# A change to a kernel

A Trainium2 kernel in Tile. Each change is traced through the code before it is run; then its result is given, and at the end why.

## The inputs

From the reference program:

~~~python
D_MODEL = 1024
BATCH = 1
SEQ = 512
DEPTH = 1
HEAD_DIM = 64
ROPE_THETA = 500000.0
ROT_DIM = HEAD_DIM // 4
Q_BLOCK = 128
NEG_INF = -1e30
DIFF_HEADS = 4
DIFF_QK_DIM = HEAD_DIM
DIFF_V_DIM = 2 * HEAD_DIM
MLA_HEADS = 8
MLA_Q_RANK = 384
MLA_KV_RANK = 256
MLA_NOPE_DIM = 64
MLA_ROPE_DIM = 32
MLA_V_DIM = 64
DIL_PATTERNS = ((128, 1), (512, 4), (2048, 16))
DIL_GROUPS = len(DIL_PATTERNS)
DIL_HEADS = 4
DIL_QK_DIM = HEAD_DIM
DIL_V_DIM = 2 * HEAD_DIM
BRANCH_A = DIFF_HEADS * DIFF_V_DIM
BRANCH_B = MLA_HEADS * MLA_V_DIM
BRANCH_C = DIL_HEADS * DIL_V_DIM
N_BRANCHES = 3
IN_SIZES = (DIFF_HEADS * 2 * DIFF_QK_DIM, DIFF_HEADS * 2 * DIFF_QK_DIM, DIFF_HEADS * DIFF_V_DIM,
            MLA_Q_RANK, MLA_KV_RANK, MLA_ROPE_DIM,
            DIL_GROUPS * DIL_HEADS * DIL_QK_DIM, DIL_GROUPS * DIL_HEADS * DIL_QK_DIM,
            DIL_GROUPS * DIL_HEADS * DIL_V_DIM,
            N_BRANCHES * D_MODEL)
IN_WIDTH = int(sum(IN_SIZES))
N_EXPERTS = 16
TOP_K = 2
~~~

The reference program's inputs, by name, type and shape:

~~~text
x: float32 [1, 512, 1024]
positions: int32 [1, 512]
ln_in_g: float32 [1024]
ln_in_b: float32 [1024]
w_in: float32 [1, 1024, 8352]
b_gate: float32 [1, 3072]
lam_q1: float32 [1, 64]
lam_k1: float32 [1, 64]
lam_q2: float32 [1, 64]
lam_k2: float32 [1, 64]
diff_norm_g: float32 [1, 128]
mla_q_norm_g: float32 [1, 384]
mla_kv_norm_g: float32 [1, 256]
w_mla_qb: float32 [1, 384, 768]
w_mla_kvb: float32 [1, 256, 1024]
w_branch_a: float32 [1, 512, 1024]
w_branch_b: float32 [1, 512, 1024]
w_branch_c: float32 [1, 512, 1024]
w_out: float32 [1, 1024, 1024]
ln1_g: float32 [1, 1024]
ln1_b: float32 [1, 1024]
router_w: float32 [1024, 16]
router_bias: float32 [16]
w_exp_gate: float32 [1, 16, 1024, 256]
w_exp_up: float32 [1, 16, 1024, 256]
w_exp_down: float32 [1, 16, 256, 1024]
w_sh_gate: float32 [1, 1024, 256]
w_sh_up: float32 [1, 1024, 256]
w_sh_down: float32 [1, 256, 1024]
ln2_g: float32 [1, 1024]
ln2_b: float32 [1, 1024]
~~~

## The kernel

This version passes the check below. Parts that the changes do not touch are left out, as marked.

~~~python
import itertools
import math
from contextlib import ExitStack
import concourse.bass as bass
import concourse.tile as tile
from concourse import mybir
from concourse._compat import with_exitstack
import concourse._compat as _compat
def _warn_once_fixed(msg, *args, **kwargs):
    pass
_compat.warn_once_per_call_stack = _warn_once_fixed
_compat.log.warn_once_per_call_stack = _warn_once_fixed
# ... lines 13 to 18 left out
FR = mybir.dt.float32r
# ... lines 20 to 22 left out
OP = mybir.AluOpType
# ... lines 24 to 27 left out
S = 512
NT = 4
KB = 8
NE = 16
NEAR = 13, 13, 14, 14
NF, NL = max(NEAR), 16 - min(NEAR)
CAP = 128
ALPHA = 2.0 ** 0.25
LAM_INIT = 0.8 - 0.6 * math.exp(-0.0)
WCH = 2048
NEG = -1e30
# ... lines 39 to 49 stand in the diff
E0 = 4
TAIL = ("F C00 x0 H C01 x1 C10 a00 y0 y1 z01 C20 C21 C11 t00 t01 a01 z00 z10 B00 B01 S0 a10 B10 s03 a11 s09 C31 t20 z11 B11 C30 N01 S1 t10 t11 s13 a20 z20 B20 N00 m00 p00 z21 s19 B21 a21 t21 z30 m01 p01 N10 N11 S2 t30 a30 m10 t31 d0 p10 z31 s23 a31 m11 B30 s29 N20 N21 B31 p11 d1 S3 m20 U31 m21 p20 s39 U30 p21 d2 V30 e30 V31 e31")
AFTER = {0: "o2 i2", 2: "D1", 4: "D2", 6: "D3"}
def AHEAD(e):
    return [e + 3] if e < E0 else [e + 3, e + 4] if e == E0 else [e + 4]
class Recorder:
    def __init__(self, engine, ops):
        self.engine, self.ops = engine, ops
    def __getattr__(self, name):
        return lambda *a, **k: self.ops.append(lambda: getattr(self.engine, name)(*a, **k))
class Body:
# ... lines 61 to 74 left out
    def recip_sqrt_steps(self, pool, v, eps, n, exp=False):
# ... lines 76 to 80 left out
        if exp:
            nc.scalar.activation(y, ve, AF.Ln)
            nc.scalar.activation(y, y, AF.Exp, scale=-0.5)
# ... lines 84 to 95 left out
    def mm3(self, out, lh, ll, rh, rl, start, stop):
        nc = self.nc
        nc.tensor.matmul(out, lh, rh, start=start, stop=False)
        nc.tensor.matmul(out, lh, rl, start=False, stop=False)
        nc.tensor.matmul(out, ll, rh, start=False, stop=stop)
    def slot_tile(self, kind):
        n = self.wn[kind]
        self.wn[kind] = (n + 1) % sum(b[kind] for _, *b in self.wps)
        for pool, *b in self.wps:
            if n < b[kind]:
                return pool.tile([128, self.wlen], FR if kind in (1, 2) else F32, name=f"w{kind}", bufs=b[kind])
            n -= b[kind]
    def wpools(self, wlen, *pools):
        self.wlen, self.wps, self.wn = wlen, list(pools), [0, 0, 0, 0]
    def wstart(self, src, n, kind=0):
        raw = self.slot_tile(kind)
        self.nc.sync.dma_start(raw[:, :n], src)
        return raw
    def wsplit(self, raw, n, steps=1, eng=None):
        hi, lo = self.slot_tile(1), self.slot_tile(2)
        for i in range(0, n, n // steps):
            cs = slice(i, i + n // steps)
            self.split(hi[:, cs], lo[:, cs], raw[:, cs], eng)
        return hi, lo
    def wload(self, src, n):
        return self.wsplit(self.wstart(src, n), n)
    def split(self, hi, lo, src, eng=None):
        nc = self.nc
        nc.scalar.activation(hi, src, AF.Copy)
        (eng or nc.vector).tensor_sub(lo, src, hi.bitcast(F32))
    def evac(self, out, src, scale=None):
        self.alt ^= 1
        if self.alt:
            self.nc.scalar.activation(out, src, AF.Copy, scale=1.0 if scale is None else scale)
        elif scale is not None:
            self.nc.vector.tensor_scalar(out, src, scale, None, op0=OP.mult)
        else:
            self.nc.vector.tensor_copy(out, src)
    def mm_bank(self):
        return self.ps.tile([128, 512], F32, name="mm", bufs=2)
    def tr_bank(self):
        return self.ps.tile([128, 512], F32, name="tr", bufs=2)
    def sc_bank(self):
        return self.ps.tile([128, 512], F32, name="sc", bufs=2)
    def pv_bank(self):
        return self.ps.tile([128, 512], F32, name="pv", bufs=1)
    def pools(self):
        tc, ctx = self.tc, self.ctx
        self.cp = ctx.enter_context(tc.tile_pool(name="consts", bufs=1))
        self.ps = ctx.enter_context(tc.tile_pool(name="psum", bufs=1, space=PSUM))
        self.dp = ctx.enter_context(tc.tile_pool(name="dram", bufs=1, space=DRAM))
    def consts(self):
        nc, cp = self.nc, self.cp
        self.jp = cp.tile([128, 128], I32, name="jp")
# ... lines 150 to 157 stand in the diff
        return t
    def loads(self):
        self.pos = self.cp.tile([128, NT], I32, name="pos")
        self.nc.sync.dma_start(self.pos, self.a["positions"])
        self.inv = self.cols("inv_freq", 24, self.a["inv_freq"].to_broadcast([128, 24]))
    def loads2(self):
# ... lines 164 to 167 left out
        self.lam = self.t0.tile([128, 4, 64], F32, name="lam")
        self.nc.sync.dma_start(self.lam, self.a["lam"].to_broadcast([128, 256]))
    def rope_tables(self):
        nc, cp = self.nc, self.cp
        W = 24
        v = ROPE(nc)
        posf = cp.tile([128, NT], F32, name="posf")
# ... lines 175 to 177 left out
        for n in ("ang", "k", "kh", "kl", "t", "u", "cos", "sin"):
            f[n] = (cp if n in ("cos", "sin") else self.t0).tile([128, NT, W], F32, name="rp_" + n)
        sh = [128, NT, W]
        v.tensor_tensor(f["ang"], posf[:, :, None].to_broadcast(sh), inv[:, None, :].to_broadcast(sh), op=OP.mult)
        def rnd(out, src, scale):
            v.tensor_scalar(out, src, scale, None, op0=OP.mult)
# ... lines 184 to 191 left out
        for bits in (9, 21, 33):
            c = math.floor(rest * 2.0 ** bits) / 2.0 ** bits
            parts.append(c)
            rest -= c
        parts.append(rest)
# ... lines 197 to 202 left out
    def rope_sin(self):
        nc, f = self.nc, self.rope_f
        v = nc.vector
        PI = 3.1415925
        v.tensor_scalar(f["ang"], f["ang"], PI, -PI, op0=OP.min, op1=OP.max)
        v.tensor_scalar(f["t"], f["ang"], -1.0, None, op0=OP.mult)
        v.tensor_tensor(f["t"], f["t"], f["ang"], op=OP.max)
        v.tensor_scalar(f["t"], f["t"], -1.0, math.pi / 2, op0=OP.mult, op1=OP.add)
# ... lines 211 to 216 stand in the diff
        mk = cp.tile([128, 9, 128], BF, name="mk")
        ta = self.t0.tile([128, 128], F32, name="mk_a")
        tb = self.t0.tile([128, 128], F32, name="mk_b")
        def band(out, lo, hi):
            nc.vector.tensor_scalar(ta, dm, float(lo), None, op0=OP.is_lt)
            nc.vector.tensor_scalar(tb, dm, float(hi), None, op0=OP.is_gt)
# ... lines 223 to 232 left out
        ki = self.t0.tile([128, 128], I32, name="mk_i")
# ... lines 234 to 236 left out
    def vectors(self):
        nc, cp, lam = self.nc, self.cp, self.lam
        nc.vector.tensor_scalar(self.hbg, self.hbg, 0.5, None, op0=OP.mult)
        nc.vector.tensor_scalar(self.dng, self.dng, 1.0 - LAM_INIT, None, op0=OP.mult)
        pr = self.t0.tile([128, 2, 64], F32, name="lam_p")
        nc.vector.tensor_mul(pr, lam[:, 0:4:2, :], lam[:, 1:4:2, :])
        sm = cp.tile([128, 2], F32, name="lam_s")
        nc.vector.reduce_sum(sm, pr, axis=AX.X)
        nc.scalar.activation(sm, sm, AF.Exp)
        self.nlam = cp.tile([128, 1], F32, name="nlam")
        nc.vector.tensor_sub(self.nlam, sm[:, 1:2], sm[:, 0:1])
        nc.vector.tensor_scalar(self.nlam, self.nlam, -LAM_INIT, None, op0=OP.add)
        self.ones = cp.tile([128, 128], F32, name="ones")
        nc.vector.memset(self.ones, 1.0 / 128)
        self.eps6 = cp.tile([128, 1], F32, name="eps6")
        nc.vector.memset(self.eps6, 1e-6)
    def to_T(self, x, c, hi, lo):
        nc = self.nc
        for g in range(2):
            p = self.tr_bank()
            for k in range(4):
                kb = 4 * g + k
                nc.tensor.transpose(p[:, k * 128:(k + 1) * 128], x[:, kb * 128:(kb + 1) * 128], self.idf)
            sl = slice(c * 128, (c + 1) * 128)
            pv = p.rearrange("p (a b) -> p a b", a=4)
            self.split(hi[:, 4 * g:4 * g + 4, sl], lo[:, 4 * g:4 * g + 4, sl], pv)
    def ln_in(self):
        nc, tc, a = self.nc, self.tc, self.a
        self.xctx = ExitStack()
        xp = self.xctx.enter_context(tc.tile_pool(name="xnT", bufs=1, side="right", reuse_waits="tile"))
        self.xh = xp.tile([128, KB, S], FR, name="xh")
        self.xl = xp.tile([128, KB, S], FR, name="xl")
        self.octx = ExitStack()
        self.op = self.octx.enter_context(tc.tile_pool(name="outs", bufs=1, side="right", reuse_waits="tile"))
        self.wp = self.octx.enter_context(tc.tile_pool(name="w", bufs=2, side="right", reuse_waits="tile"))
        self.wpools(1024, (self.wp, 2, 3, 3, 0))
        self.qp = self.octx.enter_context(tc.tile_pool(name="qf", bufs=1, side="right", reuse_waits="tile"))
        self.xn_dram = self.dp.tile([NT, 128, D], F32, name="xn_dram")
        with tc.tile_pool(name="ln0", bufs=1) as self.l0, tc.tile_pool(name="gb0", bufs=1, side="right") as self.g0:
            self.start = {}
            with tc.manual_schedule(), tc.high_priority():
                for s in START.split():
                    self.start_step(s[0], *[int(i) for i in s[1:]])
            self.residual(RES, NT)
    def residual(self, first, last):
        for c in range(first, last):
            for g in range(2):
                if f"a{c}{g}" not in START.lower():
                    self.start_step("A", c, g)
                    self.start_step("B", c, g)
                self.nc.sync.dma_start(self.xn_dram[c][:, g * 512:(g + 1) * 512], self.start["x", c][g])
    def start_step(self, t, c, g=0):
        nc, v, a, lp, d = self.nc, self.nc.vector, self.a, self.l0, self.start
        sl, ks = slice(c * 128, (c + 1) * 128), slice(4 * g, 4 * g + 4)
# ... lines 291 to 297 stand in the diff
                nc.sync.dma_start(d["x", c][i], a["x"].rearrange("(i c) d -> c i d", c=NT)[c][:, i * 512:(i + 1) * 512])
        elif t == "G":
            d["gc"] = lp.tile([128, 2, KB], F32, name="gc")
            nc.scalar.dma_start(d["gc"], a["ln_in_c"].rearrange("p (a b) -> p a b", a=2))
        elif t == "g":
            if c == 0:
                d["gb"] = self.g0.tile([128, 2, D], F32, name="gb")
            for i in range(2):
# ... lines 306 to 312 stand in the diff
        elif t in "vV":
            (v if t == "v" else nc.gpsimd).tensor_sub(d["w", c][1], d["W", c], d["w", c][0].bitcast(F32))
            d["w", c] = [w.rearrange("p (k n) -> p k n", k=4) for w in d["w", c]]
        elif t == "s":
            d["st", c], d["mv", c] = small("st", 12).rearrange("p (a b) -> p a b", a=2), small("mv", 2)
# ... lines 318 to 331 left out
        elif t == "n":
            xs = d["x", c][g]
            nc.scalar.activation(xs, xs, AF.Identity, scale=d["rs", c], bias=d["nm", c])
        elif t == "t":
            d["p", c, g] = (self.sc_bank if c % 2 else self.tr_bank)()
            for k in range(4):
                nc.tensor.transpose(d["p", c, g][:, k * 128:(k + 1) * 128], d["x", c][g][:, k * 128:(k + 1) * 128], self.idf)
        elif t in "uU":
            u = d["u", c, g] = lp.tile([128, 4, 128], F32, name="u", bufs=4)
            p = d["p", c, g].rearrange("p (a b) -> p a b", a=4)
            for k in range(4):
                sc, b = [d["gc"][:, i, 4 * g + k:4 * g + k + 1] for i in range(2)]
                if t == "u":
                    nc.scalar.activation(u[:, k], p[:, k], AF.Identity, scale=sc, bias=b)
                else:
                    v.tensor_scalar(u[:, k], p[:, k], sc, b, op0=OP.mult, op1=OP.add)
        elif t == "h":
            if ("u", c, g) not in d:
                d["u", c, g] = d["p", c, g].rearrange("p (a b) -> p a b", a=4)
            nc.scalar.activation(self.xh[:, ks, sl], d["u", c, g], AF.Copy)
        elif t in "lL":
            (v if t == "l" else nc.gpsimd).tensor_sub(self.xl[:, ks, sl], d["u", c, g], self.xh[:, ks, sl].bitcast(F32))
        elif t in "aA":
            xs = d["x", c][g]
            (v if t == "a" else nc.gpsimd).tensor_mul(xs, xs, d["gb"][:, 0, g * 512:(g + 1) * 512])
        elif t in "bB":
            xs = d["x", c][g]
            (v if t == "b" else nc.gpsimd).tensor_add(xs, xs, d["gb"][:, 1, g * 512:(g + 1) * 512])
        elif t == "m":
            p = d["m", c // 2] = d.get(("m", c // 2)) or self.mm_bank()
            p = p.rearrange("p (c n) -> p c n", c=2)
            for k in range(4):
                kb = 4 * g + k
# ... lines 365 to 376 stand in the diff
        n = 4 * ncols
        W = [[t[:, :n].rearrange("p (k n) -> p k n", k=4) for t in self.wload(src[:, i * n:(i + 1) * n], n)]
             for i in range(2)]
        for c2 in range(2):
            p = self.mm_bank().rearrange("p (c n) -> p c n", c=2)
            for l in range(2):
                c = 2 * c2 + l
                for kb in range(KB):
                    sl = slice(c * 128, (c + 1) * 128)
                    self.mm3(p[:, l, :ncols], self.xh[:, kb, sl], self.xl[:, kb, sl], W[kb // 4][0][:, kb % 4, :],
                             W[kb // 4][1][:, kb % 4, :], kb == 0, kb == KB - 1)
            use(c2, p[:, :, :ncols])
    def rope(self, q, nh, off, half, coff):
        g = self.nc.gpsimd
        sh = [128, NT, nh, half]
        cs = self.cos[:, :, None, coff:coff + half].to_broadcast(sh)
        sn = self.sin[:, :, None, coff:coff + half].to_broadcast(sh)
        x1 = q[:, :, :, off:off + half]
        x2 = q[:, :, :, off + half:off + 2 * half]
        t = [self.qp.tile([128, 128], F32, name=f"rt{i}", bufs=1)[:, :NT * nh * half]
             .rearrange("p (c h d) -> p c h d", c=NT, h=nh) for i in range(4)]
        g.tensor_tensor(t[0], x1, cs, op=OP.mult)
        g.tensor_tensor(t[1], x2, sn, op=OP.mult)
        g.tensor_tensor(t[2], x2, cs, op=OP.mult)
        g.tensor_tensor(t[3], x1, sn, op=OP.mult)
        g.tensor_tensor(x1, t[0], t[1], op=OP.subtract)
        g.tensor_tensor(x2, t[2], t[3], op=OP.add)
# ... lines 404 to 454 stand in the diff
        nc.scalar.activation(out, src, AF.Exp, bias=nmax, scale=scale, accum_out=sm)
        nc.vector.reciprocal(rsum, sm)
    def pt_tiles(self):
        return (self.ap.tile([128, 1536], FR, name="pth", bufs=2), self.ap.tile([128, 1536], FR, name="ptl", bufs=2))
    def p_T(self, e, l, pth, ptl):
        nc = self.nc
        p = self.tr_bank()
        for kb in range(NT):
            nc.tensor.transpose(p[:, kb * 128:(kb + 1) * 128], e[:, kb * 128:(kb + 1) * 128], self.idf)
        hv = pth[:, :1024].rearrange("p (k n) -> p k n", k=NT)[:, :, l * 128:(l + 1) * 128]
# ... lines 465 to 486 stand in the diff
                self.latent_norm()
            elif t == "T":
                self.latent_T()
            elif t == "Q":
# ... lines 491 to 499 stand in the diff
            pth, ptl = self.pt_tiles()
            for l in range(2):
                qt = 2 * half + l
# ... lines 503 to 512 stand in the diff
                    nc.vector.tensor_scalar(nm, mx, -0.125, None, op0=OP.mult)
                    e = self.E()[:, :S]
                    self.softmax_exp(sc, e, nm, 0.125, rs[:, m:m + 1])
                    es.append(e)
                r2 = self.small(1, "r2")
                nc.vector.tensor_mul(r2, rs[:, 1:2], self.nlam)
                nc.vector.tensor_scalar(es[1], es[1], r2, None, op0=OP.mult)
                nc.vector.scalar_tensor_tensor(es[0], es[0], rs[:, 0:1], es[1], op0=OP.mult, op1=OP.add)
                self.p_T(es[0], l, pth, ptl)
            hv = pth[:, :1024].rearrange("p (k n) -> p k n", k=NT)
            lv = ptl[:, :1024].rearrange("p (k n) -> p k n", k=NT)
            for kb in range(NT):
                self.mm3(pv[:, half * 256:(half + 1) * 256], V[:, 0, kb, :], V[:, 1, kb, :], hv[:, kb, :], lv[:, kb, :],
                         kb == 0, kb == NT - 1)
        o = self.E()[:, :S]
        nc.scalar.activation(o, pv, AF.Copy)
        sq = self.E()[:, :S]
        nc.gpsimd.tensor_mul(sq, o, o)
        ms = self.tr_bank()
        nc.tensor.matmul(ms, self.ones, sq, start=True, stop=True)
        nc.scalar.activation(sq, ms, AF.Ln, bias=self.eps6)
        nc.scalar.activation(sq, sq, AF.Exp, scale=-0.5)
        nc.vector.scalar_tensor_tensor(o, o, self.dng, sq, op0=OP.mult, op1=OP.mult)
        nc.gpsimd.dma_start(self.out_dram[h], o)
    def latent_proj(self, i):
# ... lines 538 to 544 stand in the diff
        else:
            t = self.ckv = self.qf()
        def use(c2, p):
            cs = slice(2 * c2, 2 * c2 + 2)
            self.evac(t[:, cs], p[:, :, :t.shape[2]])
            if i == 1:
# ... lines 551 to 558 stand in the diff
    def latent_norm(self):
        nc = self.nc
        ss = self.ss
        nc.vector.tensor_add(ss[:, 0], ss[:, 0], ss[:, 2])
        self.lrs = self.recip_sqrt(self.ap, ss[:, 0:2].rearrange("p a b -> p (a b)"), 1e-6, 2 * NT, True)
    def latent_T(self):
        nc = self.nc
        self.lat = []
        for b in range(5):
            src, o = ((self.cq, 0), (self.cq, 1), (self.cq2, 0), (self.ckv, 0), (self.ckv, 1))[b]
            g = self.qng[:, b:b + 1] if b < 3 else self.kng[:, b - 3:b - 2]
            p = self.mm_bank()
            for c in range(NT):
                nc.tensor.transpose(p[:, c * 128:(c + 1) * 128], src[:, c, o * 128:(o + 1) * 128], self.idf)
            hi, lo = self.T(), self.T()
            if b in DT:
                nc.vector.tensor_scalar(hi, p, g, None, op0=OP.mult)
            else:
                nc.scalar.activation(hi, p, AF.Copy, scale=g)
            nc.vector.scalar_tensor_tensor(lo, p, g, hi.bitcast(F32), op0=OP.mult, op1=OP.subtract)
            self.lat.append((hi, lo))
    def b_proj(self, pr):
# ... lines 581 to 583 left out
        qw = [w[:, :576].rearrange("p (k n) -> p k n", k=3) for w in self.wload(src[:, :576], 576)]
        kw = [w[:, :512].rearrange("p (k n) -> p k n", k=2) for w in self.wload(src[:, 576:1088], 512)]
        qf, kf = [self.qf()[:, :, :192]
                  .rearrange("p c (h d) -> p c h d", h=2) for _ in range(2)]
        V = self.V()
        Vv = [V[:, i].rearrange("p c (a b) -> p c a b", a=2) for i in range(2)]
        for c in range(NT):
            sl = slice(c * 128, (c + 1) * 128)
            p = self.mm_bank()
            for k in range(3):
                self.mm3(p[:, :192], lat[k][0][:, sl], lat[k][1][:, sl], qw[0][:, k, :], qw[1][:, k, :], k == 0, k == 2)
            for k in range(2):
                self.mm3(p[:, 192:448], lat[3 + k][0][:, sl], lat[3 + k][1][:, sl], kw[0][:, k, :], kw[1][:, k, :],
                         k == 0, k == 1)
            rq, rk = [self.lrs[:, NT * i + c:NT * i + c + 1] for i in range(2)]
            self.evac(qf[:, c], p[:, :192].rearrange("p (h d) -> p h d", h=2), rq)
            kvp = p[:, 192:448].rearrange("p (a h d) -> p a h d", a=2, h=2)
            self.evac(kf[:, c, :, 0:64], kvp[:, 0], rk)
            for i in range(2):
                hi, lo = Vv[i][:, c, 0, :], Vv[i][:, c, 1, :]
                nc.scalar.activation(hi, kvp[:, 1, i, :], AF.Copy, scale=rk)
                nc.vector.scalar_tensor_tensor(lo, kvp[:, 1, i, :], rk, hi.bitcast(F32), op0=OP.mult, op1=OP.subtract)
            nc.gpsimd.tensor_copy(kf[:, c, :, 64:96], self.kr[:, c, None, :].to_broadcast([128, 2, 32]))
        self.rope(qf, 2, 64, 16, 8)
        return qf, kf, V
    def attn_b(self, pr, i, prj):
        nc = self.nc
        qf, kf, V = prj
        scale = 96 ** -0.5
        qk = []
        for src in (qf, kf):
            p = self.mm_bank()
            for c in range(NT):
                nc.tensor.transpose(p[:96, c * 128:(c + 1) * 128], src[:, c, i, :], self.idf)
            th, tl = self.T(), self.T()
            self.split(th[:96], tl[:96], p[:96])
            qk.append((th, tl))
        (qh, ql), (kh, kl) = qk
        pv = self.pv_bank()
        for half in range(2):
            pth, ptl = self.pt_tiles()
            for l in range(2):
                sl = slice((2 * half + l) * 128, (2 * half + l + 1) * 128)
                sc = self.sc_bank()
                self.mm3(sc, qh[:96, sl], ql[:96, sl], kh[:96], kl[:96], True, True)
                mx = self.small(1, "mx")
                nc.vector.reduce_max(mx, sc, axis=AX.X)
                nm = self.small(1, "nm")
                nc.vector.tensor_scalar(nm, mx, -scale, None, op0=OP.mult)
                e = self.E()[:, :S]
                r = self.small(1, "r1")
                self.softmax_exp(sc, e, nm, scale, r)
# ... lines 636 to 639 left out
            out = pv[:, half * 256:(half + 1) * 256]
            for kb in range(NT):
                w = V[:, i, kb, :]
                nc.tensor.matmul(out, w, hv[:, kb, :], start=(kb == 0), stop=False)
                nc.tensor.matmul(out, w, lv[:, kb, :], start=False, stop=(kb == NT - 1))
        o = self.E()[:64, :S]
# ... lines 646 to 652 stand in the diff
            pth, ptl = self.pt_tiles()
            g0 = [t[:, :1024].rearrange("p (k n) -> p k n", k=NT) for t in (pth, ptl)]
            g12 = [t[:, 1024:].rearrange("p (g n) -> p g n", g=2) for t in (pth, ptl)]
# ... lines 656 to 669 stand in the diff
                                               .rearrange("p a b -> p (a b)"), scale=1.0, scalar=-3e38, op0=OP.add,
                                               op1=OP.max, accum_out=mx[:, 0:1])
                nc.vector.tensor_tensor_reduce(out=e[:, S:], in0=s1[:, :256], in1=self.mk[:, 7:9, :]
                                               .rearrange("p a b -> p (a b)"), scale=1.0, scalar=-3e38, op0=OP.add,
                                               op1=OP.max, accum_out=mx[:, 1:2])
                nm = self.small(1, "nm")
                nc.vector.tensor_scalar(nm, mx[:, 0:1], mx[:, 1:2], -0.125, op0=OP.max, op1=OP.mult)
                r = self.small(1, "r1")
# ... lines 678 to 680 left out
                p = self.tr_bank()
                for g in range(2):
                    nc.tensor.transpose(p[:, g * 128:(g + 1) * 128], e[:, S + g * 128:S + (g + 1) * 128], self.idf)
                ls = slice(l * 128, (l + 1) * 128)
                self.split(g12[0][:, :, ls], g12[1][:, :, ls], p[:, :256].rearrange("p (g n) -> p g n", g=2))
            hs = slice(half * 256, (half + 1) * 256)
            for kb in range(NT):
                self.mm3(pv[:, hs], Vs[0][:, 0, kb, :], Vs[0][:, 1, kb, :], g0[0][:, kb, :], g0[1][:, kb, :],
                         kb == 0, False)
            for l in range(2):
                c = 2 * half + l
                for g in (1, 2):
                    ls = slice(l * 128, (l + 1) * 128)
                    self.mm3(pv[:, c * 128:(c + 1) * 128], Vs[g][:, 0, c, :], Vs[g][:, 1, c, :],
# ... lines 695 to 697 left out
        else:
            o = self.E()[:, :S]
            nc.scalar.activation(o, pv, AF.Copy)
            nc.gpsimd.dma_start(self.out_dram[8 + h], o)
    def attention(self):
        tc = self.tc
        self.out_dram = self.dp.tile([12, 128, S], F32, name="out_dram")
        self.g_dram = self.dp.tile([3, 8, 2, 128, S], F32, name="g_dram")
        with tc.tile_pool(name="gt", bufs=1, reuse_waits="tile") as self.gp, tc.tile_pool(name="attn", bufs=1, reuse_waits="tile") as self.ap:
# ... lines 707 to 709 left out
    def side_weights(self, src):
        raw = self.wp.tile([128, 1024], F32, name="graw", bufs=1)
        self.nc.sync.dma_start(raw, src)
        hi, lo = [self.wp.tile([128, 1024], FR, name=n, bufs=1) for n in ("ghi", "glo")]
        self.split(hi, lo, raw)
        return hi, lo
    def gm_bank(self):
        return self.ps.tile([128, 512], F32, name="gm", bufs=1)
    def gate(self, n, outs):
        nc, src = self.nc, self.a["w_gate"][n]
        if outs:
            raw = self.wp.tile([128, 1024], F32, name="graw", bufs=1)
            nc.sync.dma_start(raw, src)
            W = []
            for i in range(2):
                hi, lo = [self.op.tile([128, S], FR, name=m, bufs=4) for m in ("och", "ocl")]
                self.split(hi, lo, raw[:, i * 512:(i + 1) * 512])
                W.append([t.rearrange("p (k n) -> p k n", k=4) for t in (hi, lo)])
        else:
            t = self.wload(src, 1024) if n in WIDE else self.side_weights(src)
            W = [[w[:, i * 512:(i + 1) * 512].rearrange("p (k n) -> p k n", k=4) for w in t] for i in range(2)]
        p = self.mm_bank() if n in WIDE else self.gm_bank()
        for kb in range(KB):
            hi, lo = W[kb // 4]
            self.mm3(p, hi[:, kb % 4], lo[:, kb % 4], self.xh[:, kb], self.xl[:, kb], kb == 0, kb == KB - 1)
        t = self.gp.tile([128, S], F32, name="gt", bufs=2)
        nc.scalar.activation(t, p, AF.Tanh, scale=0.5, bias=self.hbg[:, n:n + 1])
# ... lines 737 to 747 left out
    def branch_out(self, e, k):
# ... lines 749 to 753 left out
        hi, lo = [self.op.tile([128, S], FR, name=n, bufs=4) for n in ("och", "ocl")]
        self.split(hi, lo, raw)
        return hi, lo
    def branch_mm(self, p, j, w, outs, ks):
        cs = slice(j % 2 * 128, (j % 2 + 1) * 128)
# ... lines 759 to 803 left out
    def last_branch(self, t, j):
        nc, v = self.nc, self.nc.vector
        if t == "c":
            self.outs.append([self.op.tile([128, S], FR, name=n, bufs=4) for n in ("och", "ocl")])
# ... lines 808 to 812 left out
        elif t in "bm":
# ... lines 814 to 819 left out
                (v if t == "U" else nc.gpsimd).tensor_add(g, g, u)
# ... lines 821 to 824 left out
    def mix(self):
        nc, tc, a = self.nc, self.tc, self.a
        def pool(name, ctx=self.ctx, **kw):
            return ctx.enter_context(tc.tile_pool(name=name, bufs=1, reuse_waits="tile", **kw))
# ... lines 829 to 834 left out
        raw, W, ps = {}, {}, {}
# ... lines 836 to 838 left out
        def use(i):
            self.wlen, self.wps, self.wn = sets[i]
        def part(q, c, kbs=range(KB)):
            p = ps[q, c] = ps.get((q, c)) or (self.tr_bank if (c > 1 if q < 2 else c % 2 if q == 2 else False) else self.mm_bank)()
            sl = slice(c * 128, (c + 1) * 128)
# ... lines 844 to 852 left out
        def step(t, n):
            if t == "Q":
# ... lines 855 to 859 left out
                sl = slice(2 * i, 2 * i + 2)
# ... lines 861 to 891 left out
    def region(self, part, gctx, pool):
        nc, a = self.nc, self.a
        shw, xT, ps, hs, hT, oh, ix = [], {}, {}, {}, {}, {}, {}
# ... lines 895 to 901 left out
        def token(t, n):
# ... lines 903 to 947 left out
            elif t == "D":
                x = self.x1[n]
                def use(half, y):
# ... lines 951 to 1001 left out
        nc.vector.tensor_scalar(self.Lm, self.jp, 0.0, None, op0=OP.is_gt)
        self.idb = rp.tile([128, 128], BF, name="idb")
        nc.vector.tensor_scalar(self.idb, self.jp, 0.0, None, op0=OP.is_equal)
# ... lines 1005 to 1026 left out
    def ln1_apply(self, c):
        nc, x = self.nc, self.x1[c]
        rs, nm = self.rs1[c]
        for i in range(2):
            cs = slice(i * 512, (i + 1) * 512)
            nc.scalar.activation(x[:, cs], x[:, cs], AF.Identity, scale=rs, bias=nm)
    def ln1_scale(self, c):
        nc, x, gb = self.nc, self.x1[c], self.gb1
        for i in range(2):
            cs = slice(i * 512, (i + 1) * 512)
            nc.vector.tensor_mul(x[:, cs], x[:, cs], gb[:, 0, cs])
            (nc.vector if c == NT - 1 else nc.gpsimd).tensor_add(x[:, cs], x[:, cs], gb[:, 1, cs])
    def ln1_logits(self, c, xh, xl, between=None):
# ... lines 1040 to 1042 left out
        for kb in range(KB):
# ... lines 1044 to 1047 left out
        for _ in between:
# ... lines 1049 to 1052 left out
    def route(self, tiles):
# ... lines 1054 to 1074 left out
        gs, pen = R(n, 4), R(n, 4)
        v.reduce_max(gs.rearrange("p c g -> p (c g)"), P, axis=AX.X)
        def first_max(o, src, m, op=OP.is_equal, scale=None):
            sh = list(src.shape)
# ... lines 1079 to 1114 left out
    def route_late(self):
# ... lines 1116 to 1158 left out
        for i in range(3):
            part = self.wl3[:, :, :, i]
# ... lines 1161 to 1202 left out
    def x_T(self, x, pool=None):
        xh, xl = [(pool or self.xp).tile([128, KB, 128], FR, name=n, bufs=1 if pool else 2) for n in ("xgh", "xgl")]
# ... lines 1205 to 1208 left out
        for _ in self.ffn_in_steps(xh, xl, W, p, range(KB)):
# ... lines 1210 to 1212 left out
        for kb in kbs:
# ... lines 1214 to 1231 left out
    def ffn_out(self, hT, w, use, halves=range(2)):
        w = w.rearrange("p (k n) -> p k n", k=2)
        for half in halves:
            y = self.sc_bank()
            cs = slice(half * 512, (half + 1) * 512)
# ... lines 1237 to 1243 left out
    def overflow(self):
        nc, a = self.nc, self.a
        for (c, half), (y, _) in self.yt.items():
            nc.vector.tensor_copy(self.x1[c][:, half * 512:(half + 1) * 512], y)
        free = itertools.cycle(y for y, _ in self.yt.values())
        self.mm_bank = self.tr_bank = self.sc_bank = lambda: next(free)
        with self.tc.For_i(0, NE, 1) as e:
            g = self.ep.tile([128, NT], F32, name="over_g", bufs=1)
            nc.sync.dma_start(g, self.over_dram[bass.ds(e, 1)].rearrange("e p c -> p (e c)"))
            W = self.ffn_weights([a["w_exp"][bass.ds(e, 1), i].rearrange("e p n -> p (e n)") for i in range(3)])
            for c in range(NT):
                x = self.ep.tile([128, D], F32, name="xg", bufs=4)
                nc.sync.dma_start(x, self.x1_dram[c * 128:(c + 1) * 128])
                xh, xl = self.x_T(x)
                def use(half, y):
# ... lines 1259 to 1272 left out
    def experts(self):
        nc = self.nc
        xg, W, split = self.xg, self.eW, self.esplit
        xT, hT, rows = self.exT, {}, {}
        self.yl, self.ohT, self.wsl, self.yt = {}, {}, {}, {}
        def out(e, halves=range(2)):
# ... lines 1279 to 1282 left out
            if e >= NE - NL:
# ... lines 1284 to 1286 left out
                hi, lo = self.yl[e]
                w = self.wsl[e]
                def use(half, y):
                    cs = slice(half * 512, (half + 1) * 512)
# ... lines 1291 to 1295 left out
            else:
                def use(half, y):
# ... lines 1298 to 1397 left out
    def to_tokens(self, c, half, stage=0):
        nc = self.nc
        ts, cs = slice(c * 128, (c + 1) * 128), slice(half * 512, (half + 1) * 512)
# ... lines 1401 to 1423 left out
    def ln2(self, t, c, i=0):
        nc, cs = self.nc, slice(i % 2 * 512, (i % 2 + 1) * 512)
# ... lines 1426 to 1437 left out
        elif t in "mM":
            (nc.vector if t == "m" else nc.gpsimd).tensor_mul(x[:, cs], x[:, cs], g)
        elif t in "pP":
# ... lines 1441 to 1451 left out
    def step(self, ops, n):
        for _ in range(n):
# ... lines 1454 to 1463 left out
    def moe(self):
# ... lines 1465 to 1470 left out
        most = nc.values_load(self.most[0:1, 0:1], min_val=0, max_val=S,
# ... lines 1472 to 1475 left out
def hybrid_encoder_kernel(ctx: ExitStack, tc: tile.TileContext, a, stop=None, dbg=None, cap=CAP):
    b = Body(ctx, tc, a, stop, dbg, cap)
    b.pools()
    with tc.tile_pool(name="t0", bufs=1) as b.t0:
# ... lines 1480 to 1487 left out
def layout(inp):
    import numpy as np
    i = {k: np.asarray(v) for k, v in inp.items()}
    r = {}
    r["x"] = i["x"].reshape(S, D)
    r["positions"] = i["positions"].reshape(128, NT)
    inv = [THETA ** (-np.arange(0, d, 2) / d) for d in (16, 32)]
    r["inv_freq"] = np.concatenate(inv).astype(np.float32).reshape(1, 24)
    r["ln_in_c"] = np.concatenate([i[k].reshape(KB, 128).T for k in ("ln_in_g", "ln_in_b")], axis=1)
    r["ln_in"] = np.stack([i["ln_in_g"], i["ln_in_b"]]).reshape(1, 2 * D)
    w = i["w_in"][0].reshape(KB, 128, -1)
    def blk(*parts):
# ... lines 1500 to 1517 stand in the diff
    qb = i["w_mla_qb"][0].reshape(3, 128, 4, 192)
    kvb = i["w_mla_kvb"][0].reshape(2, 128, 4, 2, 2, 64).transpose(2, 1, 0, 4, 3, 5).reshape(4, 128, 512)
    r["w_mla"] = np.concatenate([qb.transpose(2, 1, 0, 3).reshape(4, 128, 576), kvb], axis=2)
    r["b_gate"] = i["b_gate"][0].reshape(24, 128).T
    r["diff_norm_g"] = i["diff_norm_g"][0].reshape(128, 1)
    r["mla_q_norm_g"] = i["mla_q_norm_g"][0].reshape(3, 128).T
    r["mla_kv_norm_g"] = i["mla_kv_norm_g"][0].reshape(2, 128).T
    r["lam"] = np.concatenate([i["lam_q1"], i["lam_k1"], i["lam_q2"], i["lam_k2"]]).reshape(1, 256)
    br = np.stack([i[f"w_branch_{e}"][0].reshape(4, 128, 4, 256) for e in "abc"])
    r["w_br"] = br.transpose(0, 3, 2, 1, 4).reshape(3, 4, 128, 1024)
    r["w_out"] = i["w_out"][0].reshape(KB, 128, 4, 256).transpose(2, 1, 0, 3).reshape(4, 128, 2048)
    r["ln1"] = np.stack([i["ln1_g"][0], i["ln1_b"][0]]).reshape(1, 2 * D)
    r["ln2"] = np.stack([i["ln2_g"][0], i["ln2_b"][0]]).reshape(1, 2 * D)
    r["router_w"] = i["router_w"].reshape(KB, 128, NE).transpose(1, 0, 2).reshape(128, KB * NE)
    r["router_bias"] = i["router_bias"].reshape(1, NE)
    def gated(g, u, d):
        n = g.shape[0]
        gu = np.concatenate([g, u], axis=2).reshape(n, 2, 4, 128, 512).transpose(0, 1, 3, 2, 4).reshape(n, 2, 128, WCH)
        d = d.reshape(n, 1, 2, 128, D).transpose(0, 1, 3, 2, 4).reshape(n, 1, 128, WCH)
        return np.concatenate([gu, d], axis=1)
    r["w_sh"] = gated(i["w_sh_gate"], i["w_sh_up"], i["w_sh_down"])[0]
    r["w_exp"] = gated(i["w_exp_gate"][0], i["w_exp_up"][0], i["w_exp_down"][0])
    return {k: np.ascontiguousarray(v) for k, v in r.items()}
def kernel(**inputs):
    import numpy as np
# ... lines 1543 to 1546 left out
    for name, v in layout(inputs).items():
        arrays[f"in_{name}"] = v
        aps[name] = nc.dram_tensor(f"in_{name}", v.shape, mybir.dt.from_np(v.dtype), kind="ExternalInput").ap()
    aps["out"] = nc.dram_tensor("out_0", (S, D), F32, kind="ExternalOutput").ap()
# ... lines 1551 to 1553 left out
    return np.asarray(r.results[0]["out_0"]).reshape(1, S, D)
~~~

## The check

Each version is built for the chip and then run in the instruction-level simulator with its race detector on. The run must end, and the outputs must be finite and agree with the reference within bounds. A version can fail by a data race, a semaphore race, a deadlock, NaN or inf, wrong values, a read of memory that it has not written, or a refusal by the build. The simulator fills memory that was never written with NaN and refuses most reads of bytes that still belong to an earlier tile. Tile gives a tile its slot at its first write; tiles of one tag take their slots in the order in which the code first writes them, while other ready work may be reordered; a deadlock over slots is found when the kernel is built.

## Change 1, to the kernel above

~~~diff
--- before.py
+++ after.py
@@ -39,11 +39,11 @@
 THETA = 500000.0
 DT = ()
 WIDE = (21,23)
-START = ("K0 G0 X0 s0 r0 q0 W0 w0 n01 X1 g0 t01 X2 s1 W1 n00 r1 q1 u01 A00 B00 K1 n11 s2 t00 n10 t10 X3 V0 r2 q2 w1 V1 h00 s3 g1 n20 l00 h01 u10 l01 r3 h10 t11 n21 t20 m00 U11 h11 L10 m01 q3 t21 m10 U20 U21 n31 n30 t31 L11 t30 h20 h21 l20 u31 U30 h30 h31 L21 m11 l30 m20 m21 l31 m30 m31 e1 e0 K6 K3 Y04 K5 O0 K2 K4")
+START = ("K0 G0 X0 s0 r0 q0 W0 w0 n01 X1 g0 t01 X2 s1 W1 n00 r1 q1 u01 A00 B00 K1 n11 s2 t00 n10 t10 X3 V0 r2 q2 w1 V1 h00 s3 g1 n20 l00 h01 u10 l01 r3 h10 t11 n21 t20 m00 U11 h11 L10 m01 q3 t21 m10 U20 U21 n31 n30 t31 L11 t30 h20 h21 l20 u31 U30 h30 h31 L21 m11 l30 m20 m21 l31 m30 m31 e1 e0 K6 K3 Y04 K5 K7 K2 K4")
 def ROPE(nc):
     return nc.vector
 RES = 4
-PLAN = ("P0 P2 P1 S0 A0 P5 S2 A1 P3 P4 S3 A2 L0 S5 A3 L1 L2 N T Q0 H1 H0 Q1 P6 H2 H3 Q2 H4 H5 Q3 P8 H6 H7 S6 P7 S7 P9 C0 P10 S9 S10 P13 P12 P11 S12 C1 P14 S13 P15 P16 C2 S15 P17 S16 C3")
+PLAN = ("P0 K0 K1 A0 K2 K3 A1 P1 K4 K5 A2 L0 K6 K7 A3 L1 L2 N T Q0 H1 H0 Q1 P2 H2 H3 Q2 H4 H5 Q3 K8 K9 H6 H7 P3 K12 K13 C0 K10 K11 P4 C1 K14 K15 P5 K18 K19 P6 C2 K16 K17 P7 C3")
 FILL = ("G2 G0 g1 g3 G4 g5 G6 g7 G8 g13 g11 O0 G10 g9 O1 G12 O2 g15 O3 B2 B1 G14 B3 B0 g17 O4 G16 O5 O6 O7 B5 B7 G18 B4 B6 g19 g21 g23 G22 G20")
 LAST = ("r0 r1 Q00 Q01 Q02 Q03 c l3 l4 l5 m0 s0 u0 m1 s1 u1 w3 m2 x0 y0 l6 i0 s2 u2 b3 m3 x1 y1 l7 i1 s3 u3 b4 m4 x2 y2 s4 u4 b5 m5 x3 y3 s5 u5 b6 m6 x4 y4 s6 U6 b7 m7 x5 y5 i2 s7 U7 x6 y6 i3 x7 y7 A00 A01 A02 r2 e r3 g Q10 Q11 Q12 Q13 B00 B01 B02 P03 Q20 Q21 Q22 Q23 P10 P11 P12 P13 Q30 Q31 Q32 Q33")
 ORDER = ("u0 m u1 P20 P21 P30 a0 A0 P22 g0 P31 a1 A1 P23 g1 P32 T0 a2 A2 P33 b g2 a3 T1 A3 R0 M0 g3 R1 c T2 s0 N0 R2 f0 s1 T3 M1 R3 r N1 M2 f1 h0 N2 k o0 M3 i0 f2 h1 o1 N3 i1 S10 f3 D0 X h2 S11 h3")
@@ -150,8 +150,6 @@
         nc.gpsimd.iota(self.jp, pattern=[[1, 128]], base=0, channel_multiplier=-1)
         self.idf = cp.tile([128, 128], F32, name="idf")
         nc.vector.tensor_scalar(self.idf, self.jp, 0.0, None, op0=OP.is_equal)
-        self.idr = cp.tile([128, 128], FR, name="idr")
-        nc.vector.tensor_scalar(self.idr, self.jp, 0.0, None, op0=OP.is_equal)
     def cols(self, name, n, src=None):
         t = self.cp.tile([128, n], F32, name="v_" + name)
         self.nc.sync.dma_start(t, self.a[name] if src is None else src)
@@ -211,6 +209,26 @@
         nc.scalar.activation(f["sin"], f["ang"], AF.Sin)
         nc.scalar.activation(f["cos"], f["t"], AF.Sin)
         self.cos, self.sin = f["cos"], f["sin"]
+    def rope_T(self):
+        nc, cp = self.nc, self.cp
+        g = nc.gpsimd
+        E = self.t0.tile([128, NT, 2, 2, 64], F32, name="rp_E")
+        g.memset(E[:, :, 0], 1.0)
+        g.memset(E[:, :, 1], 0.0)
+        sh = [128, NT, 2, 8]
+        cs, sn = [f[:, :, None, 0:8].to_broadcast(sh) for f in (self.cos, self.sin)]
+        for i in range(2):
+            g.tensor_copy(E[:, :, 0, :, 8 * i:8 * i + 8], cs)
+        g.tensor_scalar(E[:, :, 1, :, 0:8], sn, -1.0, None, op0=OP.mult)
+        g.tensor_copy(E[:, :, 1, :, 8:16], sn)
+        self.rT = []
+        for i in range(2):
+            p = self.tr_bank()
+            for c in range(NT):
+                nc.tensor.transpose(p[:, c * 128:(c + 1) * 128], E[:, c, i].rearrange("p a b -> p (a b)"), self.idf)
+            t = self.qp.tile([128, S], F32, name=f"rT{i}")
+            nc.scalar.activation(t, p, AF.Copy)
+            self.rT.append(t)
     def masks(self):
         nc, cp = self.nc, self.cp
         dm = self.jp
@@ -291,7 +309,7 @@
         def small(name, n=1):
             return lp.tile([128, n], F32, name=f"{name}{c}")
         if t == "K":
-            (self.consts, self.loads, self.vectors, self.rope_tables, self.masks, self.rope_sin, self.loads2)[c]()
+            (self.consts, self.loads, self.vectors, self.rope_tables, self.masks, self.rope_sin, self.loads2, self.rope_T)[c]()
         elif t == "X":
             d["x", c] = [self.op.tile([128, S], FR, name=n, bufs=4).bitcast(F32) for n in ("och", "ocl")]
             for i in range(2):
@@ -306,7 +324,7 @@
                 nc.sync.dma_start(d["gb"][:, i, c * 512:(c + 1) * 512],
                                   a["ln_in"][:, i * D + c * 512:i * D + (c + 1) * 512].to_broadcast([128, 512]))
         elif t == "W":
-            d["W", c] = self.wstart(a["w_blk"][0][:, c * 1024:(c + 1) * 1024], 1024)
+            d["W", c] = self.wstart(a["w_b1"][:, c * 1024:(c + 1) * 1024], 1024)
         elif t == "w":
             d["w", c] = self.slot_tile(1), self.slot_tile(2)
             nc.scalar.activation(d["w", c][0], d["W", c], AF.Copy)
@@ -365,12 +383,10 @@
                 self.mm3(p[:, c % 2], self.xh[:, kb, sl], self.xl[:, kb, sl], d["w", g][0][:, k], d["w", g][1][:, k],
                          kb == 0, kb == KB - 1)
         elif t == "e":
-            self.q0 = getattr(self, "q0", None) or self.qf()
-            self.evac(self.q0[:, 2 * c:2 * c + 2], d["m", c].rearrange("p (c n) -> p c n", c=2))
+            self.cq = getattr(self, "cq", None) or self.qf()
+            self.evac(self.cq[:, 2 * c:2 * c + 2], d["m", c].rearrange("p (c n) -> p c n", c=2))
         elif t == "Y":
             self.residual(c, g)
-        elif t == "O":
-            self.rope(self.q0.rearrange("p c (h d) -> p c h d", d=64), 4, 0, 8, 0)
         else:
             raise ValueError(t)
     def proj(self, src, ncols, use):
@@ -404,51 +420,41 @@
     def qf(self):
         return self.qp.tile([128, NT, 256], F32, name="qf", bufs=3)
     def T(self):
-        return self.ap.tile([128, S], FR, name="T", bufs=16)
+        return self.ap.tile([128, S], FR, name="T", bufs=14)
     def V(self):
         return self.ap.tile([128, 2, NT, 128], FR, name="V", bufs=4)
     def E(self):
         return self.ap.tile([128, 768], F32, name="e", bufs=4)
     def small(self, n, name):
         return self.ap.tile([128, n], F32, name=name, bufs=6)
-    def stack_T(self, u, kind):
-        nc = self.nc
-        hl = self.ap.tile([128, NT, 3, 64], FR, name="hl", bufs=2)
-        if kind == "q":
-            nc.scalar.activation(hl[:, :, 0:3:2, :], u[:, :, None, :].to_broadcast([128, NT, 2, 64]), AF.Copy)
-        else:
-            nc.scalar.activation(hl[:, :, 0, :], u, AF.Copy)
-        nc.vector.tensor_sub(hl[:, :, 1, :], u, hl[:, :, 0, :].bitcast(F32))
-        out = []
-        for v in range(2 if kind == "q" else 1):
-            p = self.mm_bank()
-            for c in range(NT):
-                nc.tensor.transpose(p[:, c * 128:(c + 1) * 128].bitcast(FR),
-                                    hl[:, c, v:v + 2, :].rearrange("p a b -> p (a b)"), self.idr)
-            t = self.T()
-            self.evac(t, p)
-            out.append(t)
-        return out
-    def qk_block(self, blk, n_u, v_tiles=()):
-        qf = self.qf() if n_u and blk else None
-        w = 64 * n_u
+    def qk_tile(self, n):
+        nc = self.nc
+        w = [t.rearrange("p (k n) -> p k n", k=KB) for t in self.wload(self.a["w_qk"][n], 1024)]
+        p = self.mm_bank()
+        for kb in range(KB):
+            self.mm3(p, w[0][:, kb], w[1][:, kb], self.xh[:, kb], self.xl[:, kb], kb == 0, kb == KB - 1)
+        sh = self.ap.tile([128, S], F32, name="sh", bufs=1)
+        t = self.ap.tile([128, S], F32, name="rot", bufs=2)
+        nc.vector.stream_shuffle(p, sh, [*range(8, 16), *range(8), *range(16, 32)])
+        nc.vector.tensor_mul(t, p, self.rT[0])
+        nc.gpsimd.tensor_mul(sh, sh, self.rT[1])
+        nc.gpsimd.tensor_add(t, t, sh)
+        hi, lo = self.T(), self.T()
+        self.split(hi, lo, t)
+        return hi, lo
+    def v_block(self, n):
+        V = [self.V() for _ in range(2)]
         def use(c2, p):
-            if n_u:
-                self.evac(qf[:, 2 * c2:2 * c2 + 2, :w], p[:, :, :w])
-            for i, V in enumerate(v_tiles):
-                sl = slice(w + 128 * i, w + 128 * (i + 1))
-                self.split(V[:, 0, 2 * c2:2 * c2 + 2, :], V[:, 1, 2 * c2:2 * c2 + 2, :], p[:, :, sl])
-        if blk:
-            self.proj(self.a["w_blk"][blk], 256, use)
-        else:
-            qf = self.q0
-        if n_u:
-            qf = qf[:, :, :w].rearrange("p c (h d) -> p c h d", d=64)
-            if blk:
-                self.rope(qf, n_u, 0, 8, 0)
-        return qf
-    def stacks(self, qf, kinds):
-        return [self.stack_T(qf[:, :, u, :], k) for u, k in enumerate(kinds)]
+            for i, v in enumerate(V):
+                sl, cs = slice(128 * i, 128 * (i + 1)), slice(2 * c2, 2 * c2 + 2)
+                self.split(v[:, 0, cs, :], v[:, 1, cs, :], p[:, :, sl])
+        self.proj(self.a["w_v"][n], 256, use)
+        return V
+    def scores(self, jobs):
+        for i in range(3):
+            for out, q, k, h, qs, ks in jobs:
+                hs = slice(64 * h, 64 * (h + 1))
+                self.nc.tensor.matmul(out, q[i == 2][hs, qs], k[i == 1][hs, ks], start=i == 0, stop=i == 2)
     def softmax_exp(self, src, out, nmax, scale, rsum):
         nc = self.nc
         sm = self.small(1, "sm")
@@ -465,22 +471,19 @@
         lv = ptl[:, :1024].rearrange("p (k n) -> p k n", k=NT)[:, :, l * 128:(l + 1) * 128]
         self.split(hv, lv, p.rearrange("p (k n) -> p k n", k=NT))
     def steps(self):
-        q, V, U, prj = {}, {}, {}, {}
+        U, V, prj = {}, {}, {}
         for s in PLAN.split():
             t, n = s[0], int(s[1:] or 0)
             if t == "P":
-                V[n] = [self.V() for _ in range(n % 3 if n >= 6 else 2 * (n % 3 == 1))]
-                q[n] = self.qk_block(n, len(self.kinds(n)), V[n])
-            elif t == "S":
-                U[n] = self.stacks(q.pop(n), self.kinds(n))
+                V[n] = self.v_block(n)
+            elif t == "K":
+                U[n] = self.qk_tile(n)
             elif t == "A":
-                b = 3 * (n // 2)
-                u = U.pop(b + 2 * (n % 2))
-                self.attn_a(n, u[:2], u[2:], V[b + 1].pop(0))
+                self.attn_a(n, U.pop(2 * n), U.pop(2 * n + 1), V[n // 2].pop(0))
             elif t == "C":
-                b = 6 + 3 * n
-                u = U.pop(b) + U.pop(b + 1)
-                self.attn_c(n, u[:3], u[3:], V.pop(b + 1) + V.pop(b + 2))
+                b, v, o = 8 + 6 * (n // 2), 2 + 3 * (n // 2), n % 2
+                u = [U[b + 2 * o]] * 2 + [U[b + 4]], [U[b + 2 * o + 1]] * 2 + [U[b + 5]]
+                self.attn_c(n, *u, (o, 1 - o, 1 - o), V[v + 2 * o] + [V[v + 1].pop(0)])
             elif t == "L":
                 self.latent_proj(n)
             elif t == "N":
@@ -491,9 +494,7 @@
                 prj[n] = self.b_proj(n)
             else:
                 self.attn_b(n // 2, n % 2, prj[n // 2])
-    def kinds(self, n):
-        return ("qqqk", "kk", "")[n % 3] if n >= 6 else "" if n % 3 == 1 else "qqkk"
-    def attn_a(self, h, qs, ks, V):
+    def attn_a(self, h, q, k, V):
         nc = self.nc
         pv = self.pv_bank()
         for half in range(2):
@@ -503,10 +504,10 @@
                 sl = slice(qt * 128, (qt + 1) * 128)
                 es = []
                 rs = self.small(2, "rs2")
+                scs = [self.sc_bank() for _ in range(2)]
+                self.scores([(scs[m], q, k, m, sl, slice(0, S)) for m in range(2)])
                 for m in range(2):
-                    sc = self.sc_bank()
-                    nc.tensor.matmul(sc, qs[m][0][:, sl], ks[m][0], start=True, stop=False)
-                    nc.tensor.matmul(sc, qs[m][1][:, sl], ks[m][0], start=False, stop=True)
+                    sc = scs[m]
                     mx = self.small(1, "mx")
                     nc.vector.reduce_max(mx, sc, axis=AX.X)
                     nm = self.small(1, "nm")
@@ -538,7 +539,7 @@
         junk = self.qp.tile([128, 128], F32, name=f"rt{i}", bufs=1).bitcast(BF)
         if i == 0:
             self.ss = self.ap.tile([128, 3, NT], F32, name="b_ss", bufs=1)
-            t = self.cq = self.qf()
+            t = self.cq
         elif i == 1:
             t = self.cq2 = self.qf()[:, :, :128]
             self.kr = self.ap.tile([128, NT, 32], F32, name="kr", bufs=1)
@@ -551,8 +552,14 @@
                 self.evac(self.kr[:, cs], p[:, :, 128:160])
             n, k = t.shape[2], (0, 2, 1)[i]
             for c in range(2):
-                self.nc.scalar.activation(junk[:, :n], t[:, 2 * c2 + c, :], AF.Square, scale=(384 if k != 1 else 256) ** -0.5,
-                                          accum_out=self.ss[:, k, 2 * c2 + c, None])
+                square(2 * c2 + c, n, k)
+        def square(c, n, k):
+            self.nc.scalar.activation(junk[:, :n], t[:, c, :], AF.Square, scale=(384 if k != 1 else 256) ** -0.5,
+                                      accum_out=self.ss[:, k, c, None])
+        if i == 0:
+            for c in range(NT):
+                square(c, 256, 0)
+            return
         self.proj(self.a[f"w_b{i + 1}"], (256, 160, 256)[i], use)
         if i == 1:
             self.rope(self.kr[:, :, None, :], 1, 0, 16, 8)
@@ -646,7 +653,7 @@
         nc.scalar.activation(o, pv[64:128], AF.Copy)
         nc.vector.tensor_add(o, pv[:64], o)
         nc.gpsimd.dma_start(self.out_dram[4 + pr, 64 * i:64 * (i + 1)], o)
-    def attn_c(self, h, q, k, Vs):
+    def attn_c(self, h, q, k, part, Vs):
         nc = self.nc
         pv = self.pv_bank()
         for half in range(2):
@@ -656,14 +663,13 @@
             for l in range(2):
                 c = 2 * half + l
                 sl = slice(c * 128, (c + 1) * 128)
-                s0 = self.sc_bank()
-                for v in range(2):
-                    nc.tensor.matmul(s0, q[0][v][:, sl], k[0][0], start=(v == 0), stop=(v == 1))
-                s1 = self.sc_bank()
-                for g in (1, 2):
-                    for v in range(2):
-                        nc.tensor.matmul(s1[:, (g - 1) * 128:g * 128], q[g][v][:, sl], k[g][0][:, sl],
-                                         start=(v == 0), stop=(v == 1))
+                s0, s1 = self.sc_bank(), self.sc_bank()
+                for i in range(3):
+                    for g in range(3):
+                        hs = slice(64 * part[g], 64 * (part[g] + 1))
+                        nc.tensor.matmul(s1[:, (g - 1) * 128:g * 128] if g else s0, q[g][i == 2][hs, sl],
+                                         k[g][i == 1][hs, sl if g else slice(0, S)], start=i == 0 and g < 2,
+                                         stop=i == 2 and g != 1, skip_group_check=g > 0)
                 e = self.E()
                 mx = self.small(2, "mx2")
                 nc.vector.tensor_tensor_reduce(out=e[:, :S], in0=s0, in1=self.mk[:, 3 - c:7 - c, :]
@@ -1500,18 +1506,21 @@
         b = np.concatenate([w[:, :, o:o + n] for o, n in parts], axis=2)
         return b.transpose(1, 0, 2).reshape(128, -1)
     cq, ck, cv = 2208, 2976, 3744
-    blks = []
+    qk = []
+    for h in range(4):
+        qk += [blk((128 * h, 128)), blk((512 + 128 * h, 128))]
     for p in range(2):
-        h = 256 * p
-        blks += [blk((h, 128), (512 + h, 128)), blk((1024 + h, 256)), blk((h + 128, 128), (640 + h, 128))]
-    for h in range(4):
-        q = [(cq + g * 256 + h * 64, 64) for g in range(3)]
-        k = [(ck + g * 256 + h * 64, 64) for g in range(3)]
-        v = [(cv + g * 512 + h * 128, 128) for g in range(3)]
-        blks += [blk(*q, k[0]), blk(k[1], k[2], v[0]), blk(v[1], v[2])]
+        e, o = 2 * p, 2 * p + 1
+        for gs in (((0, e), (1, e)), ((1, o), (0, o)), ((2, o), (2, e))):
+            qk += [blk(*[(b + g * 256 + h * 64, 64) for g, h in gs]) for b in (cq, ck)]
+    r["w_qk"] = np.stack(qk)
+    v = [blk((1024 + 256 * p, 256)) for p in range(2)]
+    for p in range(2):
+        e, o = 2 * p, 2 * p + 1
+        v += [blk(*[(cv + g * 512 + h * 128, 128) for g, h in gs]) for gs in (((0, e), (1, e)), ((2, e), (2, o)), ((0, o), (1, o)))]
+    r["w_v"] = np.stack(v)
     g0 = 5280
     r["w_gate"] = np.stack([blk((g0 + 128 * n, 128)) for n in range(24)])
-    r["w_blk"] = np.stack(blks)
     r["w_b1"] = blk((1536, 256))
     r["w_b2"] = blk((1792, 128), (2176, 32))
     r["w_b3"] = blk((1920, 256))
~~~

### Trace

1. Hunks in order.
- START: `O0` becomes `K7`. PLAN: new K (q/k tile) and P (V block) steps.
- `idr` removed.
- `rope_T`: `rp_E` [128,4,2,2,64] in `t0`, tag `tr`, `rT0`/`rT1` [128,512] in `qp`.
- `W` loads `w_b1`; `e` fills `self.cq` (tag `qf`); `O` removed.
- `T` bufs 16 to 14; `hl` removed; `qk_tile` (tags `mm`, `sh` ×1, `rot` ×2, `T`), `v_block`, `scores`.
- `steps`: new indices for A and C.
- `attn_a`: both `sc` banks taken together.
- `latent_proj(0)` only squares `cq`.
- `attn_c`: 3×3 matmuls with K=64, new start/stop flags.
- `layout`: `w_qk` (20 tiles), `w_v` (8 blocks).

2. Rope tables. `K5` writes `cos` and `sin` before `K7` reads them. The two memsets cover `E[:, :, 0]` and `E[:, :, 1]` fully. Cos goes to columns 0:8 and 8:16 of each head; −sin goes to 0:8 and +sin to 8:16. GpSimd touches SBUF only. The transpose input is [128,128], and output column c·128+i is token (i,c), the same column order `sl` gives `xh`. ScalarE evacuates all 512 columns. Tile emits the semaphores, including those between the GpSimd neighbours.

3. Does the rotation match `rope`? Take `sh` as the shuffled `p`. The mask has 32 entries. Row 0 gets `p[8]`: p0·cos − p8·sin, which is `t[0]-t[1]`. Row 8 gets `p[0]`: p8·cos + p0·sin. If the mask repeats per 32 partitions, rows 32–47 and 96–111 are swapped too, but `rT[1]` is 0 and `rT[0]` is 1 there, so they pass unchanged. Rows 64–79 rotate the second head. The swap is its own inverse, so mask direction does not matter.

4. Who writes `sh` before `nc.gpsimd.tensor_mul(sh, sh, self.rT[1])`? Only `stream_shuffle(p, sh, [...])` can. Every other call here puts the output first. Read that way, K0 would read an unwritten `sh` and overwrite the projection. Read source first, `p` goes to `sh` and step 3 holds. The Trainium skill does not say which order this call takes. The following lines, which use `p` as the projection and `sh` as its shuffled copy, fit only source first. The operands are legal either way: VectorE may read PSUM, with one PSUM input and fp32. This point stays open.

5. `qk_tile` matmul. `blk` of 128 columns gives [128, 8·128] = 1024 elements, matching `wload(..., 1024)`. lhsT is [128,128] and rhs `xh[:, kb]` is [128,512], one bank, with start at kb=0 and stop at kb=7. `tensor_mul(t, p, rT[0])` has one PSUM input. Both readers of `p` run on VectorE, so no two engines read that bank.

6. Indices for A. A0 pops U0 and U1, columns 0:128 and 512:640. A3 pops U6 and U7, columns 384:512 and 896:1024. V[0] serves A0 and A1; V[1] serves A2 and A3. `scores` issues hi·hi, hi·lo, lo·hi, since the booleans index (hi, lo). Map m uses rows 64m:64m+64 of both operands.

7. Do two row tiles write one bank? The Trainium skill, "PSUM — Partial Sum Buffer", forbids that at the same time. In `attn_a`, rows 0:64 write `scs[0]` and rows 64:128 write `scs[1]`, two live tiles in two banks. In `attn_c`, `part = (o, 1-o, 1-o)`: g=0 writes `s0`, while g=1 and g=2 write `s1` from the same rows. A reused slot waits for its readers, which waited for the matmuls. The tuple `part` closes this.

8. Written-bits in `s1`. At i=0, g=1 has start and clears the whole bank on all four quadrants (M=128), then sets columns 0:128. g=2 has no start, finds 128:256 clear and overwrites. At i=1 and i=2 both add. The same page gives this as a working idiom for disjoint columns, and states that matmuls land in program order. `skip_group_check=g > 0` covers the missing start on g=2 and the missing stop on g=1. The reader takes `s1[:, :256]`, all of it written.

9. Indices for C.
- C0: b=8, v=2, o=0. q = U8, U8, U12 with parts 0,1,1. U8 holds (0,e),(1,e) and U12 holds (2,o),(2,e), so all three groups are head e. Vs = V[2] plus (2,e).
- C1: U10 holds (1,o),(0,o), parts 1,0,0. Vs = V[4] plus (2,o).
- C3: b=14, v=5: U16, U17, U18, U19, V[7], V[6].
PLAN builds each before use: K8 K9 K12 K13 P2 P3 before C0, K10 K11 P4 before C1, K16 K17 P7 before C3.

10. Slot counts.
- `T` (14): A needs 4. `latent_T` holds 10 until Q3 and each H needs 4, which is exactly 14; the next H waits only on the previous H's score matmuls. After Q3, K8 and K9 hold 4, H6 adds 4, and C1 needs 8 with 4 more for K14 and K15.
- `V` (4): Q1 plus P2 is 3. P3 makes 4 once H7 frees Q3's tile, and H7 precedes it. P4 after C0 makes 3. P5 and P6 make 4 after C1.
- `qf` (3): `cq` from START, `cq2` and `ckv` are all read in step T before Q0 asks for two.
No tag waits on later work.

11. The latent path. `w_b1` is [128,2048], two halves of 1024 as `w_blk[0]` was. `e1` and `e0` write all four chunks of `cq`. L0 writes `ss[:, 0, 0..3]` with scale 384^−0.5, as before. `square` is defined before `proj` calls `use`. Removing `O` is right, because `cq` takes no rotation.

12. Space per partition. During attention: `qp` +4096; `T` −4096; `hl` −6144; `sh` and `rot` +6144; `idr` −512; net −512 bytes. The start phase grows by 8192 − 512 bytes while the `attn` pool is not open. PSUM tags are unchanged. The lines that run PLAN and FILL, and any other use of `idr`, are left out.

13. Weighing. Layout, flags, banks and slot counts all close on printed lines. No fault is certain. The possible ones rank as follows: first the argument order in step 4, which would give an unwritten read at K0; then a build refusal of float32r operands starting at partition 64, where the position itself is legal because both operands start there. Among the accesses that can be decided, the riskiest is the shared `s1` bank, closed by `start=i == 0 and g < 2` and `(o, 1 - o, 1 - o)`. The forecast is a pass, with moderate confidence because of step 4.

Verdict before the run: it passes the check (chance of passing: 56 in 100).

### Result

The version read memory that it had not written, or went out of bounds.

~~~text
RuntimeError: Attempt to read data for sbuf tensor sh_695 (id: 96) accessed memory that's uninitialized
~~~

## Trying a fix

Step 4 of the trace found this fault as its first reading: the message's `sh`, here `sh_695`, is read uninitialized because `nc.vector.stream_shuffle(p, sh, [...])` takes its output first. The call then reads `sh` and writes the bank `p`, so the repair swaps those two operands and keeps the mask.

~~~diff
--- before.py
+++ after.py
@@ -436,5 +436,5 @@
         sh = self.ap.tile([128, S], F32, name="sh", bufs=1)
         t = self.ap.tile([128, S], F32, name="rot", bufs=2)
-        nc.vector.stream_shuffle(p, sh, [*range(8, 16), *range(8), *range(16, 32)])
+        nc.vector.stream_shuffle(sh, p, [*range(8, 16), *range(8), *range(16, 32)])
         nc.vector.tensor_mul(t, p, self.rT[0])
         nc.gpsimd.tensor_mul(sh, sh, self.rT[1])
~~~

With the output first, `sh` is written in full from the projection in `p` before `tensor_mul(sh, sh, self.rT[1])` reads it, and `p` stays intact for the product with `rT[0]`. Slots and space do not change. What remains is what the first fault hid: a shuffle that refuses a PSUM source, the K=64 matmuls at partition 64, or the start flags in `s1`. A pass is likely. Chance of passing: 77 in 100.

The patched version passed the check.

The run confirms the swap: values agree, so the shuffle accepted the PSUM source `p`, and step 3's rotation holds. None of the hidden faults that the forecast feared appeared; the patched version was not run on a chip. The patch cures the fault, adds no ordering and gives up no part of the change. No other printed line calls `stream_shuffle`, so the code shows no second place to mend.

## Why change 1 failed

`stream_shuffle` takes its output first, as `tensor_mul(t, p, ...)` and `transpose(p[...], ...)` do in this kernel; the rule comes from those calls and is borne out by the repair. Before the change no printed line here shuffled: `rope` rotated the evacuated projection with output-first calls whose temporaries were written before they were read. A chip would be harmed too (not run): stale SBUF bytes would replace the projection in each of the 20 q/k tiles.

The trace in hindsight. Step 4 stated the failure: "Read that way, K0 would read an unwritten `sh` and overwrite the projection." It also noted "Every other call here puts the output first." It then leaned on intent, "The following lines ... fit only source first", and left the point open. Those lines show what the author wanted, not what the call does, while the convention of the other calls was evidence on the signature itself. Step 3 had already assumed the good reading with "Take `sh` as the shuffled `p`". Step 13 ranked this fault first, yet forecast a pass. Its second suspicion, float32r operands starting at partition 64, stands unchanged in the patched version and was not refused by the build. Step 5 rests on the same reading: "Both readers of `p` run on VectorE" is false for the failing version, where the shuffle writes `p` and only `tensor_mul(t, p, self.rT[0])` reads it.

To carry over. When a change adds a call to an engine instruction new to the kernel, read its operands by the output-first order of the kernel's other calls, not by what the following lines intend. If the second operand of such a VectorE call is a fresh tile that only later calls write, forecast an unwritten read.
